# A change to a kernel

A Trainium2 kernel in raw Bass. Each change is traced through the code before it is run; then its result is given, and at the end why.

## The inputs

From the reference program:

~~~python
D_MODEL = 1024
BATCH = 1
SEQ = 512
DEPTH = 1
D_MIX = 2 * D_MODEL
D_ATT = D_MIX // 2
ATT_HEAD_DIM = 64
ATT_HEADS = D_ATT // ATT_HEAD_DIM
ATT_STEPS = 128
DILATIONS = (1, 4, 16)
D_SSM = D_MIX - D_ATT
SSM_HEAD_DIM = 64
SSM_HEADS = D_SSM // SSM_HEAD_DIM
SSM_GROUPS = 2
SSM_STATE = 128
CONV_WIDTH = 4
CHUNK = 128
D_CONV = D_SSM + 2 * SSM_GROUPS * SSM_STATE
D_IN_PROJ = 4 * D_ATT + D_SSM + D_CONV + SSM_HEADS
SPLITS = (D_ATT, 2 * D_ATT, 3 * D_ATT, 4 * D_ATT, 4 * D_ATT + D_SSM, 4 * D_ATT + D_SSM + D_CONV)
NORM_EPS = 1e-5
N_MIXERS = 2
EPS = 1e-6
GDN_QK_HEADS = 8
GDN_V_HEADS = 16
GDN_HEAD_DIM = 128
GDN_CONV = 4
GDN_CHUNK = 64
GDN_QK_W = GDN_QK_HEADS * GDN_HEAD_DIM
GDN_V_W = GDN_V_HEADS * GDN_HEAD_DIM
GDN_CONV_W = 2 * GDN_QK_W + GDN_V_W
GDN_IN = GDN_CONV_W + GDN_V_W + 2 * GDN_V_HEADS
NSA_HEADS = 16
NSA_GROUPS = 4
NSA_HPG = NSA_HEADS // NSA_GROUPS
NSA_HEAD_DIM = 64
NSA_CMP_LEN = 32
NSA_CMP_STRIDE = 16
NSA_SLC_LEN = 64
NSA_TOP_K = 8
def setup_inputs(seed=0):
    out = dict(first_inputs(seed))
    for name, value in second_inputs(seed + 1).items():
        if name != "x":
            out[name + "_2"] = value
    return out
def setup_inputs(seed=0):
    import zlib
    import numpy as np
    out = dict(_drawn_inputs(seed))
    spreads = {}
    factors = {'conv_b': 3.586, 'ada_b_2': 5.19, 'gdn_norm_w_2': 3.151}
    for name, (base, spread) in spreads.items():
        noise = np.random.default_rng([zlib.crc32(name.encode()), seed]).standard_normal(out[name].shape)
        drawn = base * np.exp(spread * noise) if base else spread * noise
        out[name] = jnp.asarray(drawn.astype(out[name].dtype))
    for name, factor in factors.items():
        out[name] = (out[name] * factor).astype(out[name].dtype)
    return out
~~~

## The kernel

This version passes the check below. Parts that the changes do not touch are left out, as marked.

~~~python
from contextlib import ExitStack
import numpy as np
import concourse.bass as bass
from concourse import mybir
F32 = mybir.dt.float32
F32R = mybir.dt.float32r
ALU = mybir.AluOpType
ACT = mybir.ActivationFunctionType
P = 128
SEQ, D_MODEL = 512, 1024
TT = SEQ // P
KT = D_MODEL // P
HALF = KT // 2
COLS = 512
ATT_HEADS, HD = 16, 64
SSM_HEADS, SSM_GROUPS = 16, 2
# ... lines 17 to 26 left out
QK_HEADS, V_HEADS = 8, 16
# ... lines 28 to 73 left out
class Own:
    def __init__(self, eng, sem, base=0):
        self.eng, self.sem, self.n, self.base = eng, sem, 0, base
    def did(self, ins):
        ins.then_inc(self.sem, 1)
        self.n += 1
        return self.n
    def wait(self, n=None):
        self.eng.wait_ge(self.sem, self.base + (self.n if n is None else n))
def three_products(nc, out, w_hi, w_lo, x_hi, x_lo, first, last):
    nc.tensor.matmul(out, w_hi, x_hi, start=first, stop=False, skip_group_check=True)
    nc.tensor.matmul(out, w_hi, x_lo, start=False, stop=False, skip_group_check=True)
    return nc.tensor.matmul(out, w_lo, x_hi, start=False, stop=last, skip_group_check=True)
def build(nc, a):
    ctx = ExitStack()
    with ctx:
# ... lines 90 to 94 left out
        resid = sb("resid", [P, TT, D_MODEL])
        modc = sb("modc", [P, 3 * KT])
        row_f = sb("row_f", [P, TT])
# ... lines 98 to 132 left out
class ConvStream:
# ... lines 134 to 159 left out
    def sum_taps(self, dve, b, pair):
# ... lines 161 to 163 left out
        for k in range(CONV):
            for e in tiles:
# ... lines 166 to 172 left out
                else:
                    dve.wait_ge(self.tap_step, b * 12 + step_of[e])
                    ins = nc.vector.scalar_tensor_tensor(out=acc, in0=src, scalar=tap, in1=acc,
# ... lines 176 to 182 left out
class WeightStream:
# ... lines 184 to 191 left out
    def load_ahead(sp, ahead, to, w, order=(0, 1)):
        for s in order:
            sp.dma_start(to[s], w[:, HALF * s:HALF * (s + 1), 0:COLS]).then_inc(ahead[s], 16)
# ... lines 195 to 204 left out
    def rest(self, engine, queue, s, n):
        queue.wait_ge(self.hi_ready, n * 2 + (s + 1))
        engine.tensor_tensor(self.lo[s][:], self.raw[s][:], self.hi[s][:], ALU.subtract)\
            .then_inc(self.lo_ready, 1)
    def wait_unit(self, pe, s, n):
        pe.wait_ge(self.lo_ready, n * 2 + (s + 3))
    def channels(self, pe, n, par, banks, x_hi, x_lo, banks_free):
        pe.wait_ge(banks_free, n + 1)
        for s in range(2):
            self.wait_unit(pe, s, n)
            for e in range(4):
                for kk in range(HALF):
                    k = HALF * s + kk
                    cols = slice(e * P, (e + 1) * P)
# ... lines 219 to 232 left out
class Halves:
    def __init__(self):
        self.parts = []
    def __getitem__(self, at):
        p, k, cols = at
        return self.parts[k // HALF][p, k % HALF, cols]
class StepSizes:
# ... lines 240 to 249 left out
        self.own = own = Own(dve, self.own_s)
# ... lines 251 to 254 left out
    def exponentials(self, act):
        act.wait_ge(self.abs_ok, 1)
        self.nc.scalar.activation(self.soft[:, 2], self.soft[:, 1], ACT.Exp, scale=-1.0).then_inc(self.exp_ok, 1)
        self.nc.scalar.activation(self.a_exp[:], self.a_log_row, ACT.Exp).then_inc(self.exp_ok, 1)
    def finish(self, dve):
        nc, own = self.nc, self.own
# ... lines 261 to 276 left out
        own.did(nc.vector.scalar_tensor_tensor(out=q, in0=q, scalar=1.0, in1=z, op0=ALU.add, op1=ALU.mult))
# ... lines 278 to 280 left out
        own.did(nc.vector.scalar_tensor_tensor(out=self.dt, in0=x, scalar=0.0, in1=q, op0=ALU.max, op1=ALU.add))
# ... lines 282 to 285 left out
def projections1(nc, a, ahead, split, raw, masks, small, cond, resid, qk, vals, tok, xbc, dt, adt, bias_in, pool_dmas):
# ... lines 287 to 292 left out
    with ctx:
# ... lines 294 to 306 left out
        ps = ctx.psum("ps1", [P, 8, COLS], F32)
# ... lines 308 to 429 left out
        def _(dve):
# ... lines 431 to 452 left out
            def modulate(m):
# ... lines 454 to 456 left out
                if k:
                    dve.wait_ge(mod_step, m - 1)
                    ins = nc.vector.scalar_tensor_tensor(out=acc, in0=rows, scalar=cond[:, k:k + 1], in1=acc,
# ... lines 460 to 481 left out
        def _(pe):
# ... lines 483 to 511 left out
            for e in range(4):
                for kk in range(HALF):
                    k = HALF + kk
                    cols = slice(e * P, (e + 1) * P)
# ... lines 516 to 533 left out
def attention(nc, a, ahead, mix_in, raw, m_g, resid, masks, qk, vals, tok, bias_in):
    ctx = Phase(nc, "attention")
    with ctx:
# ... lines 537 to 631 left out
        def _(dve):
            def add_bias(h, tiles):
# ... lines 634 to 637 left out
                for qt in tiles:
# ... lines 639 to 641 left out
                    nc.vector.tensor_tensor_reduce(
                        probs[:, h % 4, at:at + keys], score_bank(h % 2, qt), bias[h % 4][:, SEQ - keys:SEQ],
                        -QK_SCALE, 3e38, ALU.add, ALU.min, negmax[:, h % 4, qt:qt + 1]).then_inc(biased, 1)
# ... lines 645 to 650 left out
            def finish(h):
                x = h % 2
                dve.wait_ge(valued, h + 1)
                sums = ps_o[:, x, 0:65 * TT].rearrange("p (t c) -> p t c", c=65)
                nc.vector.reciprocal(recip[:, x, :], sums[:, :, HD]).then_inc(recip_ok, 1)
# ... lines 656 to 676 left out
        def _(act):
            def exponentials(h, tiles):
                for qt in tiles:
# ... lines 680 to 682 left out
                    nc.scalar.activation(probs[:, h % 4, at:at + keys], probs[:, h % 4, at:at + keys], ACT.Exp,
                                         scale=-1.0, bias=negmax[:, h % 4, qt:qt + 1]).then_inc(exped, 1)
# ... lines 685 to 705 left out
def scan_and_output(nc, a, ahead, wba, wba_in, mix_in, split, raw, att_f, m_g, masks, small, resid, row_f, tok, xbc, dt, adt, modc,
# ... lines 707 to 713 left out
    OUT_UNITS = ((0, 0), (0, 4), (1, 0), (1, 4), (0, 8), (0, 12), (1, 8), (1, 12))
# ... lines 715 to 717 left out
    with ctx:
# ... lines 719 to 721 left out
        m_hi = sb("m_hi", [P, KT, SEQ], F32R)
        m_lo = sb("m_lo", [P, KT, SEQ], F32R)
        decays = sb("decays", [P, 3, TT, SSM_HEADS])
        dte = sb("dte", [P, TT, SSM_HEADS])
# ... lines 726 to 735 left out
        row_b = sb("row_b", [P, D_MODEL])
# ... lines 737 to 744 left out
        ps = ctx.psum("ps", [P, 8, COLS], F32)
# ... lines 746 to 750 left out
        sums_ok, decays_ok = sem("sums_ok"), sem("decays_ok")
# ... lines 752 to 757 left out
        acc_made, added = sem("acc_made"), sem("added")
        sum_ok = sem("sum_ok")
# ... lines 760 to 774 left out
        def _(sp):
            def load_unit(u):
                half, k = OUT_UNITS[u]
                sp.wait_ge(w.lo_ready, u - 1)
                sp.dma_start(raw[u % 2][:], w_v[:, k:k + HALF, half * COLS:(half + 1) * COLS]).then_inc(w.landed[u % 2], 16)
            sp.dma_start(resid[:], a["x"].rearrange("(t p) d -> p t d", p=P)).then_inc(rows_in, 16)
            sp.dma_start(row_g[:], a["ln_g"].partition_broadcast(P)).then_inc(rows_in, 16)
            sp.dma_start(row_b[:], a["ln_b"].partition_broadcast(P)).then_inc(rows_in, 16)
# ... lines 783 to 797 left out
        def _(pe):
            pe.sem_inc(w.units_used, 2)
            def turn(e):
                bank = 7 - e % 4 if e < KT else e % 4
# ... lines 802 to 806 left out
            def ahead_of(s):
# ... lines 808 to 815 left out
                else:
                    pe.wait_ge(decays_ok, 1)
# ... lines 818 to 857 left out
            def group(i, parts=(0, 1)):
                n, t = divmod(i, TT)
                if i:
                    pe.wait_ge(added, i)
                for x in parts:
                    u = 2 * n + x
                    pe.wait_ge(w.lo_ready, u + 1)
                    if i == 0:
                        pe.wait_ge(m_lo_ok, KT if x else HALF + 1)
# ... lines 867 to 869 left out
                    elif x:
                        mm.then_inc(acc_made, 1)
# ... lines 872 to 893 left out
            for t in range(TT):
                if t == TT - 1:
                    pe.wait_ge(added, GROUPS)
# ... lines 897 to 903 left out
            for t in range(TT):
                mm = unit_tile(5, t, 4 + t, False, True)
                if t < TT - 1:
                    mm.then_inc(acc_made, 1)
# ... lines 908 to 912 left out
            for t in range(TT):
# ... lines 914 to 917 left out
                unit_tile(7, t, t, False, True).then_inc(acc_made, 1)
            pe.wait_ge(mod_in, 16)
            pe.wait_ge(added, GROUPS + 1)
# ... lines 921 to 924 left out
        def _(act):
            def round_unit(u):
                w.round(act, u % 2, u // 2)
            def high(e):
                act.wait_ge(turned, e + 1)
                bank = 7 - e % 4 if e < KT else e % 4
                nc.scalar.activation(m_hi[:, slot_of(e), :], ps[:, bank, :], ACT.Identity, scale=m_g[:, e:e + 1]).then_inc(m_hi_ok, 1)
# ... lines 932 to 946 left out
            def squares(c):
                act.wait_ge(z_ok, G * (c + 1))
                act.wait_ge(sum_ok, TT + c)
                nc.scalar.activation(junk[:], tok[:, c, D_MODEL:], ACT.Square, accum_out=sumsq[:, c:c + 1]).then_inc(sum_ok, 1)
            round_unit(0)
            act.wait_ge(sums_ok, 1)
            nc.scalar.activation(decays[:].rearrange("p n c h -> p n (c h)"), ps_c[:, 0:3, 0:TT * SSM_HEADS],
                                 ACT.Exp).then_inc(decays_ok, 1)
# ... lines 955 to 962 left out
            for t in range(TT):
                if t:
                    act.wait_ge(sum_ok, t)
                nc.scalar.activation(junk[:], tok[:, t, 0:D_MODEL], ACT.Square, accum_out=att_f[:, t:t + 1]).then_inc(sum_ok, 1)
# ... lines 967 to 982 left out
            for t in range(TT):
# ... lines 984 to 988 left out
                act.wait_ge(sum_ok, 2 * TT + t)
                nc.scalar.activation(junk[:], resid[:, t, :], ACT.Square, accum_out=row_f[:, t:t + 1])\
                    .then_inc(sum_ok, 1)
# ... lines 992 to 995 left out
        def _(pool):
            nc.gpsimd.memset(half_neg[:], -0.5).then_inc(pool_step, 1)
            steps = 1
            def rsqrt(values, of, scale, eps):
                nonlocal steps
                pool.wait_ge(pool_step, steps)
                nc.gpsimd.tensor_scalar(values, of, scale, eps, ALU.mult, ALU.add).then_inc(pool_step, 1)
# ... lines 1003 to 1020 left out
            for s in range(STEPS):
# ... lines 1022 to 1024 left out
                if s == 1:
                    pool.wait_ge(sum_ok, TT)
                    rsqrt(att_f[:], att_f[:], ALPHA ** 2 / D_MODEL, ALPHA ** 2 * EPS1)
            pool.wait_ge(sum_ok, 2 * TT)
            rsqrt(sumsq[:], sumsq[:], ALPHA ** 2 / D_MODEL, ALPHA ** 2 * EPS1)
# ... lines 1030 to 1032 left out
            def last_factor(t):
                pool.wait_ge(sum_ok, 2 * TT + t + 1)
                rsqrt(row_f[:, t:t + 1], row_f[:, t:t + 1], 1.0 / D_MODEL, EPS2)
# ... lines 1036 to 1041 left out
        def _(dve):
            own = Own(dve, own_s)
            def rest(u):
                w.rest(nc.vector, dve, u % 2, u // 2)
            def low(e):
                dve.wait_ge(m_hi_ok, e + 1)
                bank = 7 - e % 4 if e < KT else e % 4
                nc.vector.scalar_tensor_tensor(out=m_lo[:, slot_of(e), :], in0=ps[:, bank, :], scalar=m_g[:, e:e + 1],
                                               in1=m_hi[:, slot_of(e), :], op0=ALU.mult, op1=ALU.subtract).then_inc(m_lo_ok, 1)
            def steps_of(s):
# ... lines 1052 to 1055 left out
                ins = nc.vector.tensor_tensor(xdt[:, g], ps_x, head_row(dt[:, c, heads_of(g)]), ALU.mult)
                if s < FIRST:
                    if s >= G:
                        dve.wait_ge(st_made, s - 1)
                    ins = nc.vector.tensor_tensor(xdte[:, g], ps_x, head_row(dte[:, c, heads_of(g)]), ALU.mult)
# ... lines 1061 to 1073 left out
            def outputs(s):
# ... lines 1075 to 1077 left out
                if c:
                    dve.wait_ge(yo_made, s - 1)
                    own.did(nc.vector.tensor_tensor(y[:], ps_yo, head_row(decays[:, 0, c, heads_of(g)]), ALU.mult))
                    y_step = own.n
                    if s < FIRST:
                        dve.wait_ge(st_ok, s - 1)
                        own.did(nc.vector.tensor_tensor(state[:, g], state[:, g], head_row(decays[:, 2, c, heads_of(g)]), ALU.mult))
                        state_step = own.n
                dve.wait_ge(yd_made, s + 1)
                if c:
                    own.wait(y_step)
                    own.did(nc.vector.tensor_tensor(y[:], ps_yd, y[:], ALU.add))
                    y_step = own.n
                if s < FIRST:
                    dve.wait_ge(st_made, s + 1)
                    if c:
                        own.wait(state_step)
                        nc.vector.tensor_tensor(state[:, g], ps_st, state[:, g], ALU.add).then_inc(st_ok, 1)
# ... lines 1096 to 1100 left out
                own.did(nc.vector.tensor_tensor(y[:], y[:] if c else ps_yd, xs_tok[:, g], ALU.add))
                z = tok[:, c, D_MODEL + g * GW:D_MODEL + (g + 1) * GW].rearrange("p (h e) -> p h e", e=HD)
                own.wait()
                nc.vector.tensor_tensor(z, y[:], z, ALU.mult).then_inc(z_ok, 1)
            def add(half, t, bank, factor):
                x = resid[:, t, half * COLS:(half + 1) * COLS]
                nc.vector.scalar_tensor_tensor(out=x, in0=ps[:, bank, :], scalar=factor[:, t:t + 1], in1=x,
                                               op0=ALU.mult, op1=ALU.add).then_inc(added, 1)
            def add_group(i):
                n, t = divmod(i, TT)
                if i == 0:
                    dve.wait_ge(factor_ok, 1)
                    dve.wait_ge(rows_in, 80)
                if t < TT - 1:
                    dve.wait_ge(acc_made, (TT - 1) * n + t + 1)
                else:
                    dve.wait_ge(w.units_used, 2 + 2 * (n + 1))
# ... lines 1118 to 1130 stand in the diff
            masked(0)
            steps_of(1)
            masked(1)
            for s in range(STEPS):
                if 1 <= s < STEPS - 1:
                    steps_of(s + 1)
                    masked(s + 1)
                if s == TT - 1:
                    rest(2)
# ... lines 1140 to 1142 left out
                if s == TT - 1:
                    rest(3)
            rest(4)
# ... lines 1146 to 1148 left out
            rest(5)
            for e in range(KT + 4, MT):
                low(e)
            rest(6)
            dve.wait_ge(factor_ok, 2)
            for t in range(TT):
                if t < TT - 1:
                    dve.wait_ge(acc_made, 2 * (TT - 1) + t + 1)
                else:
                    dve.wait_ge(w.units_used, 8)
                dve.wait_ge(added, t + 1)
                add(0, t, 4 + t, sumsq)
            rest(7)
            for t in range(TT):
                dve.wait_ge(added, GROUPS + t + 1)
                half_stats(0, t)
            def before_factor(t):
                dve.wait_ge(acc_made, 3 * (TT - 1) + t + 1)
                dve.wait_ge(added, TT + t + 1)
                add(1, t, t, sumsq)
                dve.wait_ge(added, GROUPS + TT + t + 1)
# ... lines 1170 to 1174 left out
                own.did(nc.vector.scalar_tensor_tensor(out=resid[:, t, :], in0=resid[:, t, :],
# ... lines 1176 to 1178 left out
            def after_factor(t, step):
                dve.wait_ge(factor_ok, LAYER_FACTOR[t])
                own.wait(step)
                nc.vector.scalar_tensor_tensor(out=resid[:, t, :], in0=resid[:, t, :], scalar=ln_f[:, t:t + 1],
                                               in1=row_b[:], op0=ALU.mult, op1=ALU.add).then_inc(normed, 1)
# ... lines 1184 to 1189 left out
            own.did(nc.vector.tensor_tensor(modc[:], ps[:, 4, 0:3 * KT], mod_b[:], ALU.add))
            own.wait()
            nc.vector.scalar_tensor_tensor(out=gain[:], in0=modc[:, KT:2 * KT], scalar=1.0, in1=g_col[:],
                                           op0=ALU.add, op1=ALU.mult)
def second_mixer(nc, a, ahead, wba, wba_in, split, raw, masks, resid, row_f, modc, gain, small, z):
# ... lines 1195 to 1197 left out
    B_CONV, B_Z, N_BA = D_CONV2 // COLS, D_Z2 // COLS, 2 * V_HEADS
    NB, HB = 2, 4
    ctx = Phase(nc, "mixer2")
    with ctx:
# ... lines 1202 to 1204 left out
        with ExitStack() as last:
            w3 = [last.enter_context(nc.sbuf_tensor(f"mixer2_w3_{n}", [P, HALF, COLS], F32R)) for n in ("hi", "lo")]
# ... lines 1207 to 1214 left out
        decays = sb("decays", [P, 3, TT, V_HEADS])
# ... lines 1216 to 1235 left out
        half = sb("half", [P, 2, HB * TT])
        sums = sb("sums", [P, 2, 2, TT])
        ms = sb("ms", [P, 2, TT])
        rs = sb("rs", [P, 2, 2, TT])
        pre, acc, soft, rows = spare_buffers(resid)
# ... lines 1241 to 1246 left out
        h_hi.parts.append(sb("ha_hi", [P, HALF, SEQ], F32R))
        h_lo.parts.append(sb("ha_lo", [P, HALF, SEQ], F32R))
        with ExitStack() as early:
            h_hi.parts.append(early.enter_context(nc.sbuf_tensor("mixer2_hb_hi", [P, HALF, SEQ], F32R)))
            h_lo.parts.append(early.enter_context(nc.sbuf_tensor("mixer2_hb_lo", [P, HALF, SEQ], F32R)))
# ... lines 1252 to 1256 left out
        S = sb("S", [P, 2, P])
        junk = sb("junk", [P, 2, P])
        xn = z[:, :, 0:D_MODEL]
# ... lines 1260 to 1262 left out
        C = resid[:].rearrange("p t (m c) -> p (t m) c", c=P)
# ... lines 1264 to 1271 left out
        steps, E = es[:, 0], es[:, 1]
        O = [flat(es[:, s]).rearrange("p (h c e) -> p h c e", h=2, c=TT) for s in range(2)]
        vr = [vr_all[:, s] for s in range(2)]
        vst = flat(raw[1][:])[:, 0:2 * SEQ].rearrange("p (h t) -> p h t", h=2)
        vr_first = flat(raw[1][:])[:, 2 * SEQ:].rearrange("p (h c e) -> p h c e", h=2, c=TT)
# ... lines 1277 to 1283 stand in the diff
        ps = ctx.psum("ps", [P, 8, COLS])
        Z_BANKS = (0, 1) * 4 + (6, 7, 2, 3, 4, 5, 0, 1)
        Y_BANKS = (1, 0, 6, 7, 2, 3, 0, 1)
        psA, psZ = ps[:, 2:4, :], ps[:, 4:6, :]
        psK, psO, psW = (ps[:, b, :].rearrange("p (n c) -> p n c", c=P) for b in (0, 6, 7))
        x1_out = sem("x1_out")
# ... lines 1290 to 1306 left out
        sums_ok, decays_ok = sem("sums_ok"), sem("decays_ok")
        own_s = sem("own_s")
        pool_s = sem("pool_s")
# ... lines 1310 to 1346 left out
        wo_lo = [sem(f"wo_lo{s}") for s in range(3)]
        yp_half, yp_made, yp_out = sem("yp_half"), sem("yp_made"), sem("yp_out")
        b_used = sem("b_used")
        acc_made = sem("acc_made")
        gate_in, gate_made, gate_out = sem("gate_in"), sem("gate_made"), sem("gate_out")
        part_ok = sem("part_ok")
# ... lines 1353 to 1358 stand in the diff
        OUT_LO = [w.lo[0], w.lo[1], w3[1]]
        block = ctx.enter_context(nc.Block())
        def out_count(v, place):
            return sum(OUT_UNITS[n][place] == OUT_UNITS[v][place] for n in range(v + 1))
        def out_rest(engine, queue, v):
            slot, r = OUT_UNITS[v][:2]
            queue.wait_ge(wo_hi, v + 1)
            engine.tensor_tensor(OUT_LO[slot][:], raw[r][:], OUT_HI[slot][:], ALU.subtract).then_inc(wo_lo[slot], 1)
# ... lines 1367 to 1378 left out
        UP, LOW = slice(0, 64), slice(64, P)
# ... lines 1380 to 1389 left out
        def _(sp):
            def load(n):
                for s in range(2):
                    w.load(sp, s, n, w_in[:, HALF * s:HALF * (s + 1), n * COLS:(n + 1) * COLS])
# ... lines 1394 to 1403 left out
            def load_out(v):
                _, r, k, half = OUT_UNITS[v]
                sp.dma_start(raw[r][:], w_out[:, k:k + HALF, half * COLS:(half + 1) * COLS]).then_inc(wo_in[r], 16)
            sp.dma_start(a["x1"].rearrange("(t p) d -> p t d", p=P), resid[:]).then_inc(x1_out, 16)
# ... lines 1408 to 1482 left out
            sp.wait_ge(ux_ok, 2 * NB * HB)
            sp.dma_start(row_g, a["final_g"].partition_broadcast(P)).then_inc(row_g_in, 16)
            sp.wait_ge(v_made, NB * HB * 4)
            sp.dma_start(resid[:], a["x1"].rearrange("(t p) d -> p t d", p=P)).then_inc(x_in, 16)
            out = a["out"].rearrange("(t p) d -> p t d", p=P)
            for t in range(TT - 1):
                sp.wait_ge(last_ok, t + 1)
                sp.dma_start(out[:, t, :], resid[:, t, :]).then_inc(out_s, 16)
            for n in range(2):
                cols = slice(n * COLS, (n + 1) * COLS)
                sp.wait_ge(last_ok, TT + n)
                sp.dma_start(out[:, TT - 1, cols], resid[:, TT - 1, cols]).then_inc(out_s, 16)
            sp.wait_ge(out_s, 16 * (TT + 1))
        @block.tensor
        def _(pe):
# ... lines 1498 to 1509 left out
            for s in range(2):
                w.wait_unit(pe, s, 0)
                for e in range(4):
                    for kk in range(HALF):
                        k = HALF * s + kk
                        cols = slice(e * P, (e + 1) * P)
# ... lines 1516 to 1541 left out
            def z_triple(u, half, kk):
                n, t = divmod(u, TT)
                rows_t = slice(t * P, (t + 1) * P)
# ... lines 1545 to 1571 left out
            def build(i, j):
                slot = j % 2
                pe.wait_ge(st_in[slot], i * 128 + 32 * (j // 2 + 1))
# ... lines 1575 to 1577 left out
                elif i == 0:
                    pe.wait_ge(banks_free, B_CONV + 2)
                    pe.wait_ge(decays_ok, 1)
# ... lines 1581 to 1590 left out
                for c in range(TT):
                    cols = slice(c * P, (c + 1) * P)
# ... lines 1593 to 1617 left out
            def double(i, j, kind, lv, grp):
                bank = psZ if kind == "Z" else psA
# ... lines 1620 to 1636 left out
                for c in range(TT):
                    m = 4 * grp + c
                    out = bank[:, grp, c * P:(c + 1) * P]
# ... lines 1640 to 1650 left out
            def chunk_products(i, j, c, fill):
                slot, cols = j % 2, slice(c * P, (c + 1) * P)
                if c:
                    pe.wait_ge(s_ok, at(i, 5, j, S_COUNT[c]))
                    nc.tensor.matmul(flat(psK[:, 0:2, :]), st[:, slot, 1, cols], flat(S[:]), start=True, stop=True)\
                        .then_inc(ks_made, 1)
                    pe.wait_ge(o_ok, at(i, 4, j, c))
                    nc.tensor.matmul(flat(psO[:, 0:2, :]), st[:, slot, 0, cols], flat(S[:]), start=True, stop=True)\
                        .then_inc(qs_made, 1)
                else:
                    pe.wait_ge(st_in[slot], i * 128 + 32 * (j // 2 + 3))
# ... lines 1662 to 1669 left out
                for h in range(2):
                    rhs = R[:, h, :] if c else values_of(i, j)[:, h, 0, :]
                    mm = nc.tensor.matmul(psW[:, h, :], U[slot][:, 4 * h + c, :], rhs, start=True, stop=True)
# ... lines 1673 to 1688 left out
            def turn_m(e, bank):
                pe.wait_ge(z_ok, 8 * (e // 2 + 1))
                for t in range(TT):
                    tr = nc.tensor.transpose(ps[:, bank, t * P:(t + 1) * P], z[:, t, e * P:(e + 1) * P], ident)
                tr.then_inc(m_turned, 1)
            def y_triple(v, half, kk):
                n, t = divmod(v, TT)
                rows_t = slice(t * P, (t + 1) * P)
                k = HALF * half + kk
# ... lines 1698 to 1713 left out
                mm = three_products(nc, ps[:, Y_BANKS[v], :], m_hi[:, k, rows_t], m_lo[:, k, rows_t],
                                    w.hi[half][:, kk, :], w.lo[half][:, kk, :], k == 0, k == KT - 1)
                if kk == HALF - 1:
# ... lines 1717 to 1719 left out
                        mm.then_inc(yp_half, 1)
            def y_unit(v, half):
                for kk in range(HALF):
                    y_triple(v, half, kk)
            def y_pair(u, half):
                for v in (u, u + 1):
# ... lines 1726 to 1737 stand in the diff
                else:
                    pe.wait_ge(yp_out, 2 * TT)
                pe.wait_ge(gate_in, 1)
                nc.tensor.matmul(ps[:, 1, :], ones, diag[:, b * COLS:(b + 1) * COLS], start=True, stop=True)\
                    .then_inc(gate_made, 1)
            FIRST = [(8, 0), (9, 0), (10, 0), (8, 1), (9, 1), (11, 0), (10, 1), (11, 1)] +\
                    [(8 + n % HALF, n // HALF) for n in range(2 * HALF, TT * HALF)]
            def last_fill(n):
# ... lines 1746 to 1752 left out
                if n >= 5:
                    k, t = FIRST[n - 5]
                    pe.wait_ge(m_lo_ok, 9 + max(k - 8, t))
                    out_triple(0, k, t)
# ... lines 1757 to 1776 left out
            for i in range(NB):
# ... lines 1778 to 1839 left out
            for k, t in FIRST[11:]:
                mm = out_triple(0, k, t)
# ... lines 1842 to 1844 left out
            for t in range(TT):
                for k in (12, 13):
                    out_triple(0, k, t)
            for e in (14, 15):
                turn_m(e, 15 - e)
            pe.wait_ge(heads_out, NB)
            pe.wait_ge(wo_lo[0], 4)
            for t in range(TT):
# ... lines 1853 to 1868 stand in the diff
            act.sem_inc(w.hi_ready, 1)
            for e in range(KT):
                act.wait_ge(h_turned, e + 1)
                nc.scalar.activation(h_hi[:, e, :], ps[:, 4 + e % 4, :], ACT.Identity, scale=gain[:, e:e + 1],
                                     bias=modc[:, e:e + 1]).then_inc(high_ok, 1)
            w.round(act, 1, 0)
# ... lines 1875 to 1887 left out
            nc.scalar.activation(beta[:], ba[:, :, 0:V_HEADS], ACT.Exp, scale=-1.0).then_inc(beta_step, 1)
# ... lines 1889 to 1891 left out
            def evacuate_z(u):
                n, t = divmod(u, TT)
                act.wait_ge(zp_made, u + 1)
                nc.scalar.activation(z[:, t, n * COLS:(n + 1) * COLS], ps[:, Z_BANKS[u], :], ACT.Silu).then_inc(zp_out, 1)
# ... lines 1896 to 1902 left out
            def make_decays():
                act.wait_ge(sums_ok, 1)
                nc.scalar.activation(decays[:].rearrange("p n c h -> p n (c h)"),
                                     psA[:, 0, :].rearrange("p (n c) -> p n c", c=P)[:, 0:3, 0:TT * V_HEADS],
                                     ACT.Exp).then_inc(decays_ok, 1)
# ... lines 1908 to 1920 left out
            def squares(i, j):
# ... lines 1922 to 1924 left out
                for bank, to in ((psO, ssq), (psW, ssk)):
                    for c in range(TT):
                        nc.scalar.activation(bank[:, c, :], bank[:, c, :], ACT.Square, accum_out=to[:, j, c:c + 1])\
# ... lines 1928 to 1934 left out
            def compact(i, j):
                act.wait_ge(c_ok, at(i, 1, j, 1))
                for r in range(4):
                    rows_r = slice(32 * r, 32 * r + 32)
                    nc.scalar.activation(Cc[rows_r, 8 * j:8 * j + 8, :], C[rows_r, 8 * j:8 * j + 8, rows_r], ACT.Copy)\
                        .then_inc(cc_ok, 1)
            def evacuate(i, j, kind, lv, grp):
                q = 2 * lv + grp + 1
                ms4 = slice(4 * grp, 4 * grp + 4)
# ... lines 1944 to 1957 left out
            def out_squares(i, j, c):
# ... lines 1959 to 1961 left out
                for h in range(2):
                    nc.scalar.activation(junk[:, h, :], O[j % 2][:, h, c, :], ACT.Square, scale=P ** -0.5,
                                         accum_out=sums[:, j % 2, h, c:c + 1]).then_inc(osq_ok, 1)
            def high(e, bank):
                act.wait_ge(m_turned, e + 1)
                nc.scalar.activation(m_hi[:, e % 8, :], ps[:, bank, :], ACT.Identity, scale=m_g[:, e:e + 1])\
                    .then_inc(m_hi_ok, 1)
            def round_out(v, done, count):
                slot, r = OUT_UNITS[v][:2]
                act.wait_ge(wo_in[r], 16 * out_count(v, 1))
                act.wait_ge(done, count)
                nc.scalar.activation(OUT_HI[slot][:], raw[r][:], ACT.Copy).then_inc(wo_hi, 1)
            def evacuate_y(u):
                n, t = divmod(u, TT)
                act.wait_ge(yp_made, u + 1)
                nc.scalar.activation(partial[:, t, n * COLS:(n + 1) * COLS], ps[:, Y_BANKS[u], :], ACT.Copy).then_inc(yp_out, 1)
            def gate_out_half(b):
                act.wait_ge(gate_made, b + 1)
                nc.scalar.activation(row_b[:, b * COLS:(b + 1) * COLS], ps[:, 1, :], ACT.Copy).then_inc(gate_out, 1)
            def chunk_part(i, j, c, fill):
                if c:
                    act.wait_ge(qs_made, at(i, 3, j, c))
                    act.wait_ge(o_ok, at(i, 4, j, c))
                    for h in range(2):
                        nc.scalar.activation(qt[:, h, :], psO[:, h, :], ACT.Copy,
                                             scale=dsel[:, 0, 2 * j + h, c:c + 1]).then_inc(qt_ok, 1)
# ... lines 1988 to 2027 left out
            for i in range(NB):
# ... lines 2029 to 2088 left out
            act.wait_ge(heads_out, NB)
            for e in (12, 13):
                high(e, 13 - e)
            round_out(6, b_used, 1)
            round_out(7, o_made, NB * HB * TT)
            for e in (14, 15):
# ... lines 2095 to 2107 stand in the diff
                nc.gpsimd.memset(half[:, n, :], e).then_inc(pool_s, 1)
            pool.wait_ge(pool_s, 2)
            def log_decay_steps(i, j):
                if j:
                    pool.wait_ge(seg_made, at(i, 1, j - 1, 1))
                gs = gsel[:, 2 * j:2 * j + 2, :].rearrange("p h c -> p (h c)")
                nc.gpsimd.tensor_tensor(steps, upper.unsqueeze(1).broadcast_to([P, 8, P]),
                                        gs.unsqueeze(2).broadcast_to([P, 8, P]), ALU.mult).then_inc(steps_ok, 1)
            def expand(i, j, compact, full, done):
                for grp in range(2):
                    if done is tx_ok:
                        pool.wait_ge(v_made, at(i, 4, j - 1, 2 + grp + 1))
                    expand_group(nc.gpsimd, j, grp, compact, full, done)
            def norm_factor(i, j):
                pool.wait_ge(osq_ok, at(i, 8, j, 8))
                nc.gpsimd.tensor_tensor(ms[:], sums[:, j % 2], qe[:, j, :].unsqueeze(1).broadcast_to([P, 2, TT]),
                                        ALU.add).then_inc(pool_s, 1)
                pool.wait_ge(pool_s, at(i, 1, j, 3))
# ... lines 2126 to 2139 left out
            def add_partial(t):
                if t:
                    pool.wait_ge(part_ok, 2 * t)
                nc.gpsimd.tensor_tensor(gated, partial[:, t, :], row_b, ALU.mult).then_inc(part_ok, 1)
                pool.wait_ge(part_ok, 2 * t + 1)
                nc.gpsimd.tensor_tensor(resid[:, t, :], resid[:, t, :], gated, ALU.add).then_inc(part_ok, 1)
# ... lines 2146 to 2155 left out
            for i in range(NB):
# ... lines 2157 to 2183 left out
                else:
# ... lines 2185 to 2187 left out
                    pool.wait_ge(z_ok, 8 * (NB * HB - 1))
                    for t in range(3):
                        add_partial(t)
                gate_heads(i, HB - 1)
                norm_factor(i, HB - 1)
                finish(i, HB - 1)
            add_partial(3)
            out_rest(nc.gpsimd, pool, 7)
            for t in range(TT):
# ... lines 2197 to 2208 stand in the diff
            own = Own(dve, own_s)
            dve.sem_inc(w.lo_ready, 2)
            nc.vector.tensor_scalar(xn[:, TT - 1, :], resid[:, TT - 1, :], row_f[:, TT - 1:TT], None, ALU.mult).then_inc(xn_ok, 1)
            w.rest(nc.vector, dve, 0, 0)
            for e in range(KT):
                dve.wait_ge(high_ok, e + 1)
# ... lines 2215 to 2217 left out
                nc.vector.tensor_scalar(h_lo[:, e, :], h[:, e, :], modc[:, e:e + 1], None, ALU.add).then_inc(low_ok, 1)
            w.rest(nc.vector, dve, 1, 0)
# ... lines 2220 to 2225 left out
            w.rest(nc.vector, dve, 0, 1)
            dve.wait_ge(ba_out, 2)
            soft_steps.start(dve)
            own.did(nc.vector.memset(sign[:], 1.0))
            own.wait()
            own.did(nc.vector.memset(sign[:, 0:1], -1.0))
            w.rest(nc.vector, dve, 1, 1)
            def select(i):
# ... lines 2234 to 2238 left out
                heads = slice(i * (2 * HB), (i + 1) * (2 * HB))
# ... lines 2240 to 2242 left out
            for b in range(B_CONV):
                if b:
                    for s in range(2):
                        w.rest(nc.vector, dve, s, b + 1)
                for pair in range(2):
                    conv.sum_taps(dve, b, pair)
                if b == 1:
                    soft_steps.finish(dve).then_inc(g_ok, 1)
                    dve.wait_ge(beta_step, 1)
                    nc.vector.tensor_scalar(beta[:], beta[:], 1.0, None, ALU.add).then_inc(beta_step, 1)
# ... lines 2253 to 2255 left out
            def select_decays(i):
                if i == 0:
                    dve.wait_ge(decays_ok, 1)
                    dve.wait_ge(conv.conv_done, 4 * B_CONV + 2)
                heads = slice(i * (2 * HB), (i + 1) * (2 * HB))
                nc.vector.tensor_copy(dsel[:].rearrange("p n h c -> p n c h"), decays[:, :, :, heads]).then_inc(sel_ok, 1)
                dve.wait_ge(sel_ok, i * 3 + 3)
                dve.wait_ge(consts_in, 16)
            def scale_kq(i, j):
                dve.wait_ge(sq_ok, at(i, 8, j, 8))
                nc.vector.tensor_scalar(kss[:, j, :], ssk[:, j, :], EPS2, None, ALU.add).then_inc(kss_ok, 1)
                dve.wait_ge(kss_ok, at(i, 1, j, 1))
                own.did(nc.vector.reciprocal(r2[:, j, :], kss[:, j, :]))
                own.wait()
                own.did(nc.vector.scalar_tensor_tensor(out=nbp[:, j], in0=bsel[:, 2 * j:2 * j + 2, :], scalar=-1.0,
# ... lines 2271 to 2293 left out
            def factors(i):
                nc.vector.tensor_scalar(qe[:], ssq[:], EPS2, P * EPS2, ALU.add, ALU.mult).then_inc(scales_ok, 1)
# ... lines 2296 to 2300 left out
            def invert_32(i, beside):
                dve.wait_ge(cc_ok, at(i, 4, HB - 1, 4))
                own.did(nc.vector.transpose(Cf[:, 0:1024].rearrange("p (c s) -> p c s", s=32),
# ... lines 2304 to 2339 left out
            def chunk_part(i, j, c, fill):
                slot = j % 2
# ... lines 2342 to 2359 left out
                if c < TT - 1:
# ... lines 2361 to 2363 left out
                    if c:
                        dve.wait_ge(s_ok, at(i, 5, j, S_COUNT[c]))
                        for h in range(2):
                            nc.vector.scalar_tensor_tensor(out=S[:, h, :], in0=S[:, h, :],
                                                           scalar=dsel[:, 2, 2 * j + h, c:c + 1], in1=psK[:, 2 + h, :],
                                                           op0=ALU.mult, op1=ALU.add).then_inc(s_ok, 1)
# ... lines 2370 to 2373 left out
                out = O[slot][:, :, c, :]
                if c == 0 and j >= 2:
                    dve.wait_ge(z_gated, at(i, 1, j - 2, 1))
                if c:
                    dve.wait_ge(qt_ok, at(i, 6, j, 2 * c))
                    nc.vector.tensor_tensor(out, psO[:, 2:4, :], qt[:], ALU.add).then_inc(o_ok, 1)
# ... lines 2380 to 2382 left out
            def low(e, bank):
                dve.wait_ge(m_hi_ok, e + 1)
                nc.vector.scalar_tensor_tensor(out=m_lo[:, e % 8, :], in0=ps[:, bank, :], scalar=m_g[:, e:e + 1],
                                               in1=m_hi[:, e % 8, :], op0=ALU.mult, op1=ALU.subtract).then_inc(m_lo_ok, 1)
            def heads_of(i):
                select_decays(i)
                for j in range(HB):
                    if i == 0 and j == 3:
                        w.rest(nc.vector, dve, 0, B_CONV + 2)
                    scale_kq(i, j)
                    if i == 0 and j == 0:
                        for s in range(2):
                            w.rest(nc.vector, dve, s, B_CONV + 1)
# ... lines 2396 to 2401 left out
                else:
                    w.rest(nc.vector, dve, 1, B_CONV + 2)
                    invert_32(i, {15: lambda: w.rest(nc.vector, dve, 0, B_CONV + 3),
                                  21: lambda: w.rest(nc.vector, dve, 1, B_CONV + 3)})
# ... lines 2406 to 2429 left out
            for i in range(NB):
# ... lines 2431 to 2434 left out
            def finish_row(t, halves=1):
# ... lines 2436 to 2438 left out
                for n in range(halves):
                    cols = slice(n * D_MODEL // halves, (n + 1) * D_MODEL // halves)
                    nc.vector.scalar_tensor_tensor(out=resid[:, t, cols], in0=resid[:, t, cols], scalar=row_f[:, t:t + 1],
                                                   in1=row_g[:, cols], op0=ALU.mult, op1=ALU.mult).then_inc(last_ok, 1)
            def add_gated(x, y, gate, n):
                own.did(nc.vector.tensor_tensor(scratch[1][:, 0:n], y, gate, ALU.mult))
                own.wait()
# ... lines 2446 to 2452 stand in the diff
                    if half_n == 0:
                        dve.wait_ge(part_ok, 2 * (t + 1))
                    add_gated(resid[:, t, cols], ps[:, (2, 3, 4, 5, 6, 7, 0, 1)[TT * half_n + t], :], row_b[:, cols], COLS)\
# ... lines 2456 to 2461 stand in the diff
    import numpy as _np
    import concourse.bacc as _bacc
    from concourse.bass_utils import run_bass_kernel_spmd as _run
    nc = _bacc.Bacc("TRN2", target_bir_lowering=False, num_devices=1)
    f = {k: _np.ascontiguousarray(v) for k, v in inputs.items()}
    def by_channel(v):
# ... lines 2468 to 2495 left out
    a["x1"] = nc.dram_tensor("x1_kept", (SEQ, D_MODEL), F32, kind="Internal").ap()
    a["mod"] = nc.dram_tensor("mod_kept", (P, 2, MOD_COLS), F32, kind="Internal").ap()
    a["qkv"] = nc.dram_tensor("qkv_kept", (D_CONV2 // P, P, SEQ), F32, kind="Internal").ap()
    a["out"] = nc.dram_tensor("out_0", (1, SEQ, D_MODEL), F32, kind="ExternalOutput").ap()[0]
# ... lines 2500 to 2502 left out
~~~

## The check

Each version is built for the chip and then run in the instruction-level simulator with its race detector on. The run must end, and the outputs must be finite and agree with the reference within bounds. A version can fail by a data race, a semaphore race, a deadlock, NaN or inf, wrong values, a read of memory that it has not written, or a refusal by the build. The simulator fills memory that was never written with NaN and refuses most reads of bytes that still belong to an earlier tile. The race detector takes semaphore waits and drains, with what follows from them, as order. Queue order serves between TensorE's matmuls and transposes, except in the row-tile case below; on another engine it does not order a compute instruction's write after an earlier compute instruction's read, whatever the distance. It also counts as data races, when nothing orders them, two engines on one PSUM bank and 32-partition quadrant, reads included; two matmuls from different row tiles of one tiling mode into one bank and quadrant; and two Pool instructions in which different Q7 cores both read or both write the same 16 partitions, the cores being counted from each operand's start partition. A wait on an engine's compute instruction covers its earlier compute instructions. Most reads of SBUF or PSUM bytes last written under another tensor's name are refused, padding included.

## Change 1, to the kernel above

~~~diff
--- before.py
+++ after.py
@@ -1118,13 +1118,13 @@
                 add(n, t, ACC, att_f)
             def half_stats(half, t):
                 own.did(nc.vector.bn_stats(stats[:, t, half, :], resid[:, t, half * COLS:(half + 1) * COLS]))
-            rest(0)
+            dve.wait_ge(decays_ok, 1)
+            own.did(nc.vector.tensor_tensor(dte[:], dt[:], decays[:, 1], ALU.mult))
             for e in range(4):
                 low(e)
-            dve.wait_ge(decays_ok, 1)
-            own.did(nc.vector.tensor_tensor(dte[:], dt[:], decays[:, 1], ALU.mult))
             own.wait()
             steps_of(0)
+            rest(0)
             for e in range(4, KT):
                 low(e)
             rest(1)
@@ -1277,7 +1277,7 @@
         m_hi, m_lo = h_hi, h_lo
         partial = z[:, :, 0:D_MODEL]
         gated = flat(es[:, 0])
-        halves = sums[:, :, 0, :]
+        halves, last_sum = sums[:, :, 0, :], sums[:, 0, 1, TT - 1:TT]
         row_g, row_b = flat(Uc[:]), flat(Tc[:])
         diag = space_t[:, 0, 0:D_MODEL]
         scratch = [flat(ktok[:].rearrange("p j c e -> p (j c) e"))[:, D_MODEL * n:D_MODEL * (n + 1)] for n in range(2)]
@@ -1353,6 +1353,7 @@
         added, sum_ok, factor_ok, last_ok = sem("added"), sem("sum_ok"), sem("factor_ok"), sem("last_ok")
         out_s = sem("out_s")
         S_COUNT = (0, 1, 3, 5)
+        QUARTERS = (slice(0, COLS // 2), slice(COLS // 2, COLS))
         OUT_UNITS = ((0, 0, 0, 0), (1, 0, 4, 0), (0, 0, 0, 1), (1, 1, 4, 1),
                      (0, 0, 8, 0), (1, 0, 12, 0), (0, 0, 8, 1), (2, 1, 12, 1))
         OUT_HI = [w.hi[0], w.hi[1], w3[0]]
@@ -1726,12 +1727,12 @@
                     y_unit(v, half)
             def out_bank(half, t):
                 return (2, 3, 4, 5, 6, 7, 0, 1)[TT * half + t]
-            def out_triple(half, k, t):
+            def out_triple(half, k, t, cols=slice(0, COLS), bank=None):
                 v = 4 + 2 * half + (k - 8) // HALF
                 slot = OUT_UNITS[v][0]
                 rows_t = slice(t * P, (t + 1) * P)
-                return three_products(nc, ps[:, out_bank(half, t), :], m_hi[:, k - 8, rows_t], m_lo[:, k - 8, rows_t],
-                                      OUT_HI[slot][:, k % HALF, :], OUT_LO[slot][:, k % HALF, :], k == 8, k == 15)
+                return three_products(nc, ps[:, out_bank(half, t) if bank is None else bank, cols],
+                                      m_hi[:, k - 8, rows_t], m_lo[:, k - 8, rows_t], OUT_HI[slot][:, k % HALF, cols], OUT_LO[slot][:, k % HALF, cols], k == 8, k == 15)
             def gate_row(b):
                 if b:
                     pe.wait_ge(gate_out, b)
@@ -1853,16 +1854,23 @@
                 if t == 2:
                     pe.wait_ge(m_lo_ok, 16)
                 for k in range(8, 12):
-                    out_triple(1, k, t)
+                    out_triple(1, k, t, QUARTERS[0] if t == TT - 1 else slice(0, COLS))
             for t in range(TT):
                 for k in (14, 15):
                     mm = out_triple(0, k, t)
                 mm.then_inc(acc_made, 1)
             pe.wait_ge(wo_lo[2], 1)
-            for t in range(TT):
+            for t in range(TT - 1):
                 for k in range(12, 16):
                     mm = out_triple(1, k, t)
                 mm.then_inc(acc_made, 1)
+            for k in range(12, 16):
+                mm = out_triple(1, k, TT - 1, QUARTERS[0])
+            mm.then_inc(acc_made, 1)
+            pe.wait_ge(added, 1)
+            for k in range(8, 16):
+                mm = out_triple(1, k, TT - 1, QUARTERS[1], 2)
+            mm.then_inc(acc_made, 1)
         @block.scalar
         def _(act):
             act.dma_start(masks2[:], a["masks2"]).then_inc(consts_in, 16)
@@ -2095,13 +2103,19 @@
                 high(e, 15 - e)
             for half_n in range(2):
                 cols = slice(half_n * COLS, (half_n + 1) * COLS)
-                for t in range(TT):
+                for t in range(TT - half_n):
                     n = TT * half_n + t
                     act.wait_ge(added, n + 1)
                     if n:
                         act.wait_ge(sum_ok, n)
                     nc.scalar.activation(scratch[0][:, cols], resid[:, t, cols], ACT.Square, scale=D_MODEL ** -0.5,
                                          accum_out=halves[:, half_n, t:t + 1]).then_inc(sum_ok, 1)
+            for n, quarter in enumerate(QUARTERS):
+                cols = slice(COLS + quarter.start, COLS + quarter.stop)
+                act.wait_ge(added, 2 * TT + n)
+                act.wait_ge(sum_ok, 2 * TT - 1 + n)
+                nc.scalar.activation(scratch[0][:, cols], resid[:, TT - 1, cols], ACT.Square, scale=D_MODEL ** -0.5,
+                                     accum_out=(halves[:, 1, TT - 1:TT], last_sum)[n]).then_inc(sum_ok, 1)
         @block.gpsimd
         def _(pool):
             for n, e in enumerate((0.5, -0.5)):
@@ -2197,12 +2211,17 @@
                 pool.wait_ge(sum_ok, t + 1)
                 nc.gpsimd.tensor_scalar(halves[:, 0, t:t + 1], halves[:, 0, t:t + 1], 1.0, EPS2, ALU.mult, ALU.add)\
                     .then_inc(pool_s, 1)
+            pool.wait_ge(pool_s, 2 + NB * HB + TT)
             for t in range(TT):
                 pool.wait_ge(sum_ok, TT + t + 1)
-                pool.wait_ge(pool_s, 2 + NB * HB + TT)
-                nc.gpsimd.tensor_tensor(row_f[:, t:t + 1], halves[:, 0, t:t + 1], halves[:, 1, t:t + 1], ALU.add)\
-                    .then_inc(pool_s, 1)
-                pool.wait_ge(pool_s, 2 + NB * HB + TT + t + 1)
+                if t == TT - 1:
+                    nc.gpsimd.tensor_tensor(halves[:, 0, t:t + 1], halves[:, 0, t:t + 1], halves[:, 1, t:t + 1], ALU.add)\
+                        .then_inc(pool_s, 1)
+                    pool.wait_ge(pool_s, 2 + NB * HB + TT + t + 1)
+                    pool.wait_ge(sum_ok, 2 * TT + 1)
+                other = last_sum if t == TT - 1 else halves[:, 1, t:t + 1]
+                nc.gpsimd.tensor_tensor(row_f[:, t:t + 1], halves[:, 0, t:t + 1], other, ALU.add).then_inc(pool_s, 1)
+                pool.wait_ge(pool_s, 2 + NB * HB + TT + t + 1 + t // (TT - 1))
                 nc.gpsimd.tensor_tensor(row_f[:, t:t + 1], row_f[:, t:t + 1], half[:, 1, 0:1], ALU.pow).then_inc(factor_ok, 1)
         @block.vector
         def _(dve):
@@ -2446,7 +2465,7 @@
                 return nc.vector.tensor_tensor(x, x, scratch[1][:, 0:n], ALU.add)
             for half_n in range(2):
                 cols = slice(half_n * COLS, (half_n + 1) * COLS)
-                for t in range(TT):
+                for t in range(TT - half_n):
                     dve.wait_ge(acc_made, TT * half_n + t + 1)
                     if half_n or t:
                         dve.wait_ge(added, TT * half_n + t)
@@ -2456,6 +2475,11 @@
                         .then_inc(added, 1)
                     if half_n and t in (1, 2):
                         finish_row(t - 1)
+            for n, quarter in enumerate(QUARTERS):
+                cols = slice(COLS + quarter.start, COLS + quarter.stop)
+                dve.wait_ge(acc_made, 2 * TT + n)
+                dve.wait_ge(added, 2 * TT - 1 + n)
+                add_gated(resid[:, TT - 1, cols], ps[:, 1 + n, quarter], row_b[:, cols], COLS // 2).then_inc(added, 1)
             finish_row(2)
             finish_row(3, 2)
 def kernel(**inputs):
~~~

### Trace

1. The hunks in order.
   - Scan DVE: the `dte` product with its `decays_ok` wait moves ahead of `low(0..3)`, and `rest(0)` moves after `steps_of(0)`.
   - `last_sum` names `sums[:, 0, 1, 3:4]`.
   - `QUARTERS` holds column slices 0:256 and 256:512.
   - `out_triple` gains `cols` and `bank`.
   - PE tail: the last tile (half 1, t = 3) is split. Quarter 0 goes to bank 1 and quarter 1 to bank 2, after a wait on `added`; `acc_made` gains one increment.
   - ACT tail: half 1 runs t = 0..2, then two quarter squares on `sum_ok`.
   - Pool: the `pool_s` wait is hoisted, and t = 3 adds twice.
   - DVE tail: half 1 runs t = 0..2, then two quarter `add_gated`, on `added`.

2. Scan, `dte`. Could waiting on `decays_ok` before `low(0)` stop the engine? ACT's printed order is `round_unit(0)`, `act.wait_ge(sums_ok, 1)`, the Exp into `decays`, with the `high` calls not printed before it. `sums_ok` comes from an unprinted line. The old order also needed `decays_ok` before `steps_of(0)`. PE's printed `pe.wait_ge(decays_ok, 1)` stands in `ahead_of`, and nothing printed makes `decays` depend on `low(0)`. `dt` is an argument filled in an earlier phase. `own.wait()` still stands after the product and before `steps_of(0)`, so the read of `dte` in `xdte` is ordered.

3. Scan, `rest(0)`. Can anything ahead of it need `lo_ready`? PE's group 0 waits `w.lo_ready, u + 1`, and also `m_lo_ok` at HALF + 1 = 5. The fifth `low` is e = 4, which already stood after `steps_of(0)`. PE therefore cannot have had group 0 in front of the products that `steps_of(0)` needs. SP's `load_unit(2)` waits `lo_ready` ≥ 1 before overwriting `raw[0]`, so the later read of `raw[0]` stays protected. Order `rest(0)`, `rest(1)` is kept, so increments mean the same units. What SP does after `load_unit(2)` is partly left out; its resid and row loads are printed before it. The delay costs time only on the printed lines.

4. PE counts. Half 0 gives `acc_made` 1..4. Half 1, t = 0, 1, 2 gives 5, 6, 7. Quarter 0 gives 8 and quarter 1 gives 9. DVE waits 1..4, then TT + t + 1 = 5, 6, 7, then 2·TT + n = 8 and 9. The counts agree.

5. Accumulation of quarter 0. k = 8..11 for t = 3 write bank `out_bank(1, 3)` = 1, columns 0:256, opened by k == 8. k = 12..15 continue with the same columns and close at 15. No other group lies in bank 1 in between: the half-0 products go to banks 2..5, and t = 0..2 of half 1 to banks 6, 7, 0. The earlier reads of banks 0 and 1 by `high`/`low` are behind `pe.wait_ge(m_lo_ok, 16)` at t == 2. That holds for t = 3 too.

6. Quarter 1 in bank 2. Does DVE still read bank 2 as PE writes it? Bank 2 is half 0, t = 0. `add_gated` reads PSUM in its first multiply, and the following add on `x` carries `added` = 1 after `own.wait()`. PE's `pe.wait_ge(added, 1)` therefore follows the read. The Trainium skill's PSUM page says a first matmul clears the written bits of the whole bank in its quadrants; the half-0 sums there are consumed, so that loss is harmless. The group runs k = 8..15 complete: first at 8, last at 15, 24 matmuls on 256 columns. DVE's read of `ps[:, 1 + n, quarter]` gives bank 1 columns 0:256 and bank 2 columns 256:512, matching. While DVE reads bank 1, PE is in bank 2.

7. Are the operands for k = 8..11 still whole at that late point? v = 6 + (k − 8)//4: unit 6 in slot 0, unit 7 in slot 2. In `OUT_UNITS` slot 0 is used by units 0, 2, 4, 6, so unit 6 is the last; unit 7 alone holds slot 2. `wo_lo[0]` ≥ 4 and `wo_lo[2]` ≥ 1 were awaited. `m_hi` and `m_lo` indices 0..7 hold e = 8..15, the last `high`/`low`. Late writers are `scratch`, `resid`, `row_f` and `sums`, none of these names. The placing of `ktok` is left out, so no alias can be shown.

8. Cycle test: `added` = 1 needs `acc_made` 1, already issued ahead on PE, and `part_ok` ≥ 2 from `add_partial(0)`. `add_partial` needs nothing of the final PE group. The wait ends.

9. DVE `added`: 1..7 from the loops. n = 0 waits 7 and makes 8; n = 1 waits 8 and makes 9. Each wait covers the last add that read `scratch[1]`, so rewriting 256 columns is ordered. `part_ok` ≥ 8 was met at half 0, t = 3, so resid row 3 is ready. The calls `finish_row(0)` and `finish_row(1)` still fall after t = 1 and t = 2, needing factors of rows 0 and 1; ACT needs only `added` 5 and 6 for these. No circular wait.

10. ACT `sum_ok`: the loops give 4 + 3 = 7. Quarter 0 waits `added` 8 and `sum_ok` 7, giving 8; quarter 1 waits `added` 9 and `sum_ok` 8, giving 9. Columns are 512:768 and 768:1024, covering the half exactly. The accumulators are `halves[:, 1, 3]` = `sums[:, 1, 0, 3]` and `last_sum` = `sums[:, 0, 1, 3]`; `halves` takes only index 0 in the third place, so the two are distinct. Does a Pool read of `sums[:, 0]` still run? `norm_factor(1, 2)` reads it. DVE has waited `part_ok` 8, from `add_partial(3)`, which follows even `finish(i, HB - 1)` on Pool. ACT's wait on `added` inherits that.

11. Pool counts. `pool_s` starts with 2 memsets, 8 `norm_factor` increments (the wait `at(i, 1, j, 3)` shows one each), and 4 epsilon steps: 14. t = 0..2 give 15, 16, 17, each waited as 14 + t + 1. At t = 3 the first add gives 18, waited as 18; `sum_ok` 9 is awaited; the second add gives 19, waited as 14 + 4 + 3//3 = 19. `last_sum` is written before it is read. The in-place add on `halves[:, 0, 3]` follows the epsilon write through the hoisted wait on 14. All operands start at partition 0, so each Q7 core keeps its own partitions.

12. Last row: `finish_row(3, 2)` gets its factor from Pool after `sum_ok` 9, thus after both quarter adds and both ACT reads. Its wait line is left out; the counts for SP, `last_ok` 4 and 5, are unchanged by the diff. The epsilon enters once, in half 0, and the three partial sums add to the mean square.

13. The riskiest new access is PE's write of bank 2, closed by `pe.wait_ge(added, 1)`; next is the reuse of slot 0 and `last_sum`, both ordered. No fault was found, so the forecast is that the version completes with correct values. The residual doubt lies in unprinted SP, PE and ACT lines of the scan.

Verdict before the run: it passes the check (chance of passing: 88 in 100).

### Result

The version passed the check. It also gave the right result on a Trainium2 chip.

## Why change 1 passed

A near version failed with a data race:

~~~text
PsumBankConflict: PSUM bank conflict (core 0): DVE READ(mixer2_ps) and the earlier PE WRITE(mixer2_ps) both use PSUM bank 1, partitions 0-31, and nothing orders them: the earlier instruction is PE instruction #4682 and engine DVE is only synchronized with PE instructions through #4670.
Prior Instruction I-7489 :  PE Matmult out=[dt.float32@mixer2_ps_set+768:[[4096, 128], [1, 256]]] in=[dt.float32r@mixer2_w3_hi_set+1792:[[2048, 128], [1, 256]], dt.float32r@mixer2_hb_lo_set+1920:[[2048, 128], [1, 128]]] start_tensor_calc=False stop_tensor_calc=True tile_size=(128, 128) tile_position=(0, 0)  update:S[mixer2_acc_made]++1
[cut]
~~~

From that version to this one:

~~~diff
--- before.py
+++ after.py
@@ -1728,10 +1728,10 @@
             def out_bank(half, t):
                 return (2, 3, 4, 5, 6, 7, 0, 1)[TT * half + t]
-            def out_triple(half, k, t, cols=slice(0, COLS)):
+            def out_triple(half, k, t, cols=slice(0, COLS), bank=None):
                 v = 4 + 2 * half + (k - 8) // HALF
                 slot = OUT_UNITS[v][0]
                 rows_t = slice(t * P, (t + 1) * P)
-                return three_products(nc, ps[:, out_bank(half, t), cols], m_hi[:, k - 8, rows_t], m_lo[:, k - 8, rows_t],
-                                      OUT_HI[slot][:, k % HALF, cols], OUT_LO[slot][:, k % HALF, cols], k == 8, k == 15)
+                return three_products(nc, ps[:, out_bank(half, t) if bank is None else bank, cols],
+                                      m_hi[:, k - 8, rows_t], m_lo[:, k - 8, rows_t], OUT_HI[slot][:, k % HALF, cols], OUT_LO[slot][:, k % HALF, cols], k == 8, k == 15)
             def gate_row(b):
                 if b:
@@ -1855,5 +1855,5 @@
                     pe.wait_ge(m_lo_ok, 16)
                 for k in range(8, 12):
-                    out_triple(1, k, t)
+                    out_triple(1, k, t, QUARTERS[0] if t == TT - 1 else slice(0, COLS))
             for t in range(TT):
                 for k in (14, 15):
@@ -1865,8 +1865,11 @@
                     mm = out_triple(1, k, t)
                 mm.then_inc(acc_made, 1)
-            for cols in QUARTERS:
-                for k in range(12, 16):
-                    mm = out_triple(1, k, TT - 1, cols)
-                mm.then_inc(acc_made, 1)
+            for k in range(12, 16):
+                mm = out_triple(1, k, TT - 1, QUARTERS[0])
+            mm.then_inc(acc_made, 1)
+            pe.wait_ge(added, 1)
+            for k in range(8, 16):
+                mm = out_triple(1, k, TT - 1, QUARTERS[1], 2)
+            mm.then_inc(acc_made, 1)
         @block.scalar
         def _(act):
@@ -2477,5 +2480,5 @@
                 dve.wait_ge(acc_made, 2 * TT + n)
                 dve.wait_ge(added, 2 * TT - 1 + n)
-                add_gated(resid[:, TT - 1, cols], ps[:, 1, quarter], row_b[:, cols], COLS // 2).then_inc(added, 1)
+                add_gated(resid[:, TT - 1, cols], ps[:, 1 + n, quarter], row_b[:, cols], COLS // 2).then_inc(added, 1)
             finish_row(2)
             finish_row(3, 2)
~~~

The easiest place to break is the split last tile. DVE reads its first quarter while PE is still computing the second.

In the near version both quarters sat in bank 1, as `for cols in QUARTERS:` around `out_triple(1, k, TT - 1, cols)`. `acc_made` rose after the first quarter, DVE began `ps[:, 1, quarter]`, and PE went on writing the other columns of bank 1. The message shows this: a DVE READ of bank 1 against PE #4682, whose output has 256 columns from offset 768 (bank 1, columns 256:512) and `update:S[mixer2_acc_made]++1`, while DVE was synchronized only through #4670. The twelve instructions #4671 to #4682 are the four `three_products` calls of the second quarter.

The rule comes from the message and the Trainium skill's PSUM page: two engines on one bank and quadrant collide even at disjoint columns.

Here the second quarter goes to bank 2, through `out_triple(1, k, TT - 1, QUARTERS[1], 2)`, and DVE reads `ps[:, 1 + n, quarter]`. Bank 2 held half 0, t = 0. `pe.wait_ge(added, 1)` holds PE until DVE's add for that tile, which follows the PSUM read. All of k = 8..15 is computed there, so the sum is complete. No version with the second quarter in bank 2 but without that wait is shown.

The trace in hindsight. The forecast was right. Steps 5 and 6 decided it: quarter 0 closes in bank 1, quarter 1 is built whole in bank 2 behind `pe.wait_ge(added, 1)`, and "While DVE reads bank 1, PE is in bank 2". Step 2 rested on the unprinted increment of `sums_ok`, step 7 on the unprinted placing of `ktok`, step 12 on the unprinted wait in `finish_row`, and step 3 on scan lines partly left out. The simulator pass settles these for its run: neither the moved `rest(0)` nor the new waits deadlock, and no race was reported on `last_sum` or the reused slots.

To carry over. When an output tile is split by columns so that its first part is read while the rest is computed, check that the parts lie in different PSUM banks, and that the borrowed bank's last reader is awaited before the new write.
